# Two stacked transformer blocks with three-branch mixers and gated feed-forward layers

A Trainium2 kernel in Tile, and a series of changes to it. Each change is traced through the code, then its result is given.

Weights stream from DRAM as chunks of eight 128x128 blocks. Each chunk is loaded into `raw`, split into the high and low parts `wh` and `wl`, and handed out in packed order by `wtile` or `wchunk`. `mm3` forms each product from three TensorE matmuls (high by high and the two cross terms) that accumulate in one of four PSUM banks of tag `mm`. ScalarE and VectorE evacuate the banks into `[P, 2, T]` tiles of tag `s`, which has 45 slots, and side generators for attention, convolution, norms and the Fourier branch are advanced between chunks. The framework's dependency tracking and slot releases order the engines, and the packed order together with the Python call order decides which weight block each matmul receives.

## The inputs

The reference program's inputs, by name, type and shape:

~~~text
x: float32 [1, 256, 1024]
w_in: float32 [2, 1024, 6912]
attn_sinks: float32 [2, 8]
conv_w: float32 [2, 3, 512]
w_branch_a: float32 [2, 512, 1024]
w_branch_b: float32 [2, 512, 1024]
w_branch_c: float32 [2, 512, 1024]
w_out: float32 [2, 1024, 1024]
ln1_g: float32 [2, 1024]
ln1_b: float32 [2, 1024]
w_ffn_gate: float32 [2, 1024, 2816]
w_ffn_up: float32 [2, 1024, 2816]
w_ffn_down: float32 [2, 2816, 1024]
ln2_g: float32 [2, 1024]
ln2_b: float32 [2, 1024]
c_2: float32 [1, 1024]
ctx_2: float32 [1, 256, 1024]
c_ctx_2: float32 [1024]
w_ada_2: float32 [2, 1024, 9216]
b_ada_2: float32 [2, 9216]
g_ffn1_2: float32 [2, 1024]
w1_ffn1_2: float32 [2, 1024, 2816]
w3_ffn1_2: float32 [2, 1024, 2816]
w2_ffn1_2: float32 [2, 2816, 1024]
g_mix_2: float32 [2, 1024]
w_in_2: float32 [2, 1024, 1952]
w_dw_2: float32 [2, 31, 384]
b_dw_2: float32 [2, 384]
ln_g_conv_2: float32 [2, 384]
ln_b_conv_2: float32 [2, 384]
w_pw_conv_2: float32 [2, 384, 1024]
b_pw_conv_2: float32 [2, 1024]
g_qnorm_2: float32 [2, 384]
w_uq_2: float32 [2, 384, 768]
g_kvnorm_2: float32 [2, 256]
w_ukv_2: float32 [2, 256, 1024]
w_o_mla_2: float32 [2, 512, 1024]
w_fourier_2: float32 [2, 512, 1024]
b_fourier_2: float32 [2, 1024]
w_bgate_2: float32 [2, 1024, 3072]
b_bgate_2: float32 [2, 3072]
w_out_2: float32 [2, 1024, 1024]
g_ffn2_2: float32 [2, 1024]
w1_ffn2_2: float32 [2, 1024, 2816]
w3_ffn2_2: float32 [2, 1024, 2816]
w2_ffn2_2: float32 [2, 2816, 1024]
g_final_2: float32 [1024]
~~~

## The kernel

This version passes the check below. Parts that the changes do not touch are left out, as marked.

~~~python
import contextlib
import math
import numpy as np
import concourse.bass as bass
import concourse.tile as tile
from concourse import mybir
from concourse.masks import make_identity
F32 = mybir.dt.float32
F32R = mybir.dt.float32r
BF16 = mybir.dt.bfloat16
I32 = mybir.dt.int32
AF = mybir.ActivationFunctionType
ALU = mybir.AluOpType
AX = mybir.AxisListType
PSUM = bass.MemoryType.PSUM
P = 128
D = 1024
KD = D // P
T = 256
DEPTH = 2
NHID = 22
ALPHA = (2 * DEPTH) ** 0.25
NADA = 72
ADA = [2.6, 9, 2.4, 1.35, 1.2, 15, 8]
CONV_RATE = [1, 4, 3, 3]
APART = 4
ATTN_START = [2, 2]
BIG = 1.0e30
GROUPS = [(0, 4), (4, 10), (10, 16), (16, 22)]
EARLY = [(0, 2), (2, 4), (4, 6), (6, 12)]
GROUPS_E = [(0, 4), (4, 8), (8, 12), (12, 17), (17, 22)]
PERM_HEADS = [0, 4, 1, 5, 2, 6, 3, 7]
A_Q, A_K, A_V, B_H, B_B, B_C, C_Q, C_K, C_V, G_A, G_B, G_C = 0, 4, 5, 6, 10, 14, 18, 22, 26, 30, 38, 46
W1_G1 = [A_K, A_V, A_Q, A_Q + 1, A_Q + 2, A_Q + 3, C_Q, C_Q + 1]
W1_G2 = [C_K, C_K + 1, C_Q + 2, C_K + 2, C_Q + 3, C_K + 3]
Z_A, Z_G, Z_CQ, Z_CKV, Z_KR, Z_F = 0, 3, 6, 9, 11, 12
W2_G1 = [Z_CKV, Z_CKV + 1, Z_KR, Z_CQ, Z_CQ + 1, Z_CQ + 2, Z_G, Z_A]
W2_G2 = [Z_G + 1, Z_A + 1, Z_G + 2, Z_A + 2]
BRANCHES = (2, 0, 1)
def _tiles(w):
    k, m = w.shape
    return w.reshape(k // P, P, m // P, P).transpose(0, 2, 1, 3)
def _chunks(blocks):
    a = np.concatenate(blocks, axis=0)
    n = a.shape[0]
    return a.reshape(n // 8, 8, P, P).transpose(0, 2, 1, 3).reshape(n // 8, P, 8 * P)
def _km(t, ms, ks=None):
    ks = range(t.shape[0]) if ks is None else ks
    return np.stack([t[k, m] for k in ks for m in ms])
def _mk(t, ms, ks=None):
    ks = range(t.shape[0]) if ks is None else ks
    return np.stack([t[k, m] for m in ms for k in ks])
def _wo(t):
    return np.concatenate([_km(t, range(4)), _mk(t, range(4, KD))])
def _ffn_blocks(wg, wu, wd, outer, groups=GROUPS):
    tg, tu, td = _tiles(wg), _tiles(wu), _tiles(wd)
    out = []
    def gu(hs):
        return np.stack([t[k, h] for h in hs for t in (tg, tu) for k in range(KD)])
    def down(hs):
        return _mk(td, range(KD), hs)
# ... lines 62 to 69 left out
def _head_cols(w, perm):
    k, m = w.shape
    return w.reshape(k, m // 64, 64)[:, perm].reshape(k, m)
def _rope_perm():
    return np.array([8, 9, 10, 11, 12, 13, 14, 15, 0, 1, 2, 3, 4, 5, 6, 7,
                     24, 25, 26, 27, 28, 29, 30, 31, 16, 17, 18, 19, 20, 21, 22, 23])
# ... lines 76 to 122 left out
def _cols(v):
    return v.reshape(-1, P).T
# ... lines 125 to 129 left out
    def add(name, a):
        nonlocal n
        parts.append(a)
        at[name] = (n, a.shape[1])
        n += a.shape[1]
# ... lines 135 to 142 left out
def _tables():
# ... lines 144 to 146 left out
    for window in (P, T):
# ... lines 148 to 150 left out
        dist.append(np.where((d1 >= 0) & (d1 < window), d1, BIG))
    dist = np.concatenate(dist, axis=1).astype(np.float32)
    tok = np.arange(T)
    inv = 1.0 / (10000.0 ** (np.arange(8, dtype=np.float64) * 2.0 / 16))
    ar = (tok // 64)[:, None] * inv
    ac = (tok % 64)[:, None] * inv
    ang = np.concatenate([ar, ar, ac, ac], axis=-1).T
    sign = np.where((np.arange(32) % 16) < 8, -1.0, 1.0)[:, None]
    rope = np.zeros((P, T), np.float32)
    rope[64:96] = np.cos(ang)
    rope[96:] = np.sin(ang) * sign
    c = np.arange(P)
    a1 = 2.0 * np.pi * ((c[:, None] * c[None, :]) % P) / P
    a2 = 2.0 * np.pi * ((tok[:, None] * tok[None, :]) % T) / T
    norm = 1.0 / np.sqrt(T * P)
    half = np.concatenate([np.cos(a2)[:, :P + 1], -np.sin(a2)[:, 1:P]], axis=1) * norm
    dft = np.concatenate([np.cos(a1), np.sin(a1), half[:P], half[P:]], axis=1)
    return dist, rope, dft.astype(np.float32)
class Weights:
    def __init__(self, kb, dram, ahead_split, ahead_load):
        self.kb, self.dram, self.n = kb, dram, dram.shape[0]
        self.loaded = self.split = self.pos = 0
        self.raw, self.parts = {}, {}
        self.ahead_split, self.ahead_load = ahead_split, ahead_load
        self.hold = None
        self.guard, self.guarded = None, range(0)
    def load(self, upto):
        kb = self.kb
        while self.loaded < min(upto, self.n):
            c = self.loaded
            m = 1 if c < 2 else min(kb.CPD, self.n - c)
            raw = kb.sb.tile([P, kb.CPD, 1024], F32, tag="raw", bufs=kb.NRAW, name=f"raw{c}")
# ... lines 183 to 186 left out
    def do_split(self, upto):
        kb = self.kb
        while self.split < min(upto, self.n):
# ... lines 190 to 192 left out
            hi = kb.sb.tile([P, 8, P], F32R, tag="wh", bufs=kb.NSPLIT, name=f"wh{c}")
            lo = kb.sb.tile([P, 8, P], F32R, tag="wl", bufs=kb.NSPLIT, name=f"wl{c}")
# ... lines 195 to 214 left out
class Kernel:
    NRAW, NSPLIT, NS, NADA, CPD = 6, 6, 45, 2, 1
    def __init__(self, tc, sb, ps, aps, vec_at):
        self.tc, self.nc, self.sb, self.ps = tc, tc.nc, sb, ps
        self.aps, self.vec_at = aps, vec_at
        self.n = 0
        self.sides = []
        self.last_root = None
        self.ticks = 0
        self.ada_jobs, self.ada_next = [], 0.0
        self.cur, self.cur_i = None, 8
    def act(self, out, in_, func, bias=0.0, scale=1.0, accum_out=None):
        kw = {}
        if not (isinstance(bias, float) and bias == 0.0):
            kw["bias"] = bias
        if not (isinstance(scale, float) and scale == 1.0):
            kw["scale"] = scale
        if accum_out is not None:
            kw["accum_out"] = accum_out
        return self.nc.scalar.activation(out, in_, func, **kw)
    def tt(self, out, a, b, op):
        self.nc.vector.tensor_tensor(out, a, b, op)
    def stt(self, out, a, s, b, op0, op1):
        return self.nc.vector.scalar_tensor_tensor(out, a, s, b, op0, op1)
    def ts(self, out, a, s1, s2, op0, op1=None):
        if op1 is None:
            self.nc.vector.tensor_scalar(out, a, s1, None, op0)
        else:
            self.nc.vector.tensor_scalar(out, a, s1, s2, op0, op1)
    def slot(self, name, r=False, shape=(P, 2, T)):
        self.n += 1
        return self.sb.tile(list(shape), F32R if r else F32, tag="s", bufs=self.NS, name=f"{name}_{self.n}")
    def nn(self):
        self.n += 1
        return self.n
    def small(self, name, n=2):
        self.n += 1
        return self.sb.tile([P, n], F32, tag="small", bufs=24, name=f"{name}_{self.n}")
    def bank(self, tag, name):
        self.n += 1
        return self.ps.tile([P, 2, T], F32, tag=tag, bufs={"mm": 4, "at": 2}.get(tag, 1), name=f"{name}_{self.n}")
    def vec(self, name, l=0):
        a, n = self.vec_at[(name, l)]
        return self.vecs[:, a:a + n]
    def after_root(self):
        return self.tc.issue_after(self.last_root.ins) if self.last_root else contextlib.nullcontext()
# ... lines 261 to 269 left out
    def finish(self, side):
        if side in self.sides:
            self.sides.remove(side)
        for _ in side:
            pass
    def wtile(self):
        if self.cur_i == 8:
            if self.cur is not None:
                self.tick()
            self.cur, self.cur_i = self.w.get(), 0
        i = self.cur_i
        self.cur_i += 1
        return self.cur[0][:, i, :], self.cur[1][:, i, :]
# ... lines 283 to 287 left out
    def mm(self, out, a, b, start, stop):
        return self.nc.tensor.matmul(out, a, b, start=start, stop=stop)
    def mm3(self, out, a, b, start, stop):
        self.mm(out, a[0], b[0], start, False)
        self.mm(out, a[0], b[1], False, False)
        self.last_mm = self.mm(out, a[1], b[0], False, stop)
    def split_pair(self, name, src, scale=1.0):
        hi = self.slot(name + "h", True)
        lo = self.slot(name + "l", True)
        self.split_into(hi, lo, src, scale)
        return hi, lo
    def split_into(self, hi, lo, src, scale=1.0):
        self.act(hi, src, AF.Copy, scale=scale)
        if scale == 1.0:
# ... lines 302 to 304 left out
    def split_affine(self, hi, lo, src, bias):
        a = self.act(hi, src, AF.Identity, bias=bias)
        return a, self.stt(lo, src, bias, hi.bitcast(F32), ALU.add, ALU.subtract)
    def linear(self, nm, xs, ks, done, first_outer=0, name="mm"):
        i = 0
        if first_outer:
            banks = [self.bank("mm", name) for _ in range(first_outer // 2)]
            for kk, k in enumerate(ks):
                for m in range(first_outer):
                    w = self.wtile()
                    lastk = kk == len(ks) - 1
                    self.mm3(banks[m // 2][:, m % 2, :], w, xs[k], kk == 0 and m % 2 == 0, lastk and m % 2 == 1)
            for b in range(first_outer // 2):
                done(b, banks[b], 2)
            i = first_outer
        while i < nm:
            n = min(2, nm - i)
            bank = self.bank("mm", name)
            for j in range(n):
                for kk, k in enumerate(ks):
                    w = self.wtile()
                    self.mm3(bank[:, j, :], w, xs[k], kk == 0, kk == len(ks) - 1)
            done(i // 2, bank, n)
            i += n
    def linear_tiles(self, xs, ks, done, name="mm", outer=False, hold=False):
        if hold:
            self.w.hold = self.w.pos + -(-(KD * len(ks) - (8 - self.cur_i)) // 8) - 1
        if outer:
            banks = [self.bank("mm", name) for _ in range(2)]
            for kk, k in enumerate(ks):
                for m in range(4):
                    self.mm3(banks[m // 2][:, m % 2, :], self.wtile(), xs[k],
                             kk == 0 and m % 2 == 0, kk == len(ks) - 1 and m % 2 == 1)
            for m in range(4):
                done(m, banks[m // 2][:, m % 2, :])
        for m in range(4 if outer else 0, KD):
            if m % 2 == 0 or m >= KD - 2:
                bank = self.bank("mm", name)
            for kk, k in enumerate(ks):
                self.mm3(bank[:, m % 2, :], self.wtile(), xs[k], kk == 0, kk == len(ks) - 1)
            if m >= KD - 2:
                done(m, bank[:, m % 2, :])
            elif m % 2:
                for j in range(2):
                    done(m - 1 + j, bank[:, j, :])
    def rsqrt(self, nv, n=2, keep=False):
# ... lines 351 to 354 left out
        if keep:
            y = self.sb.tile([P, n], F32, tag="root", bufs=2, name=f"root_{self.nn()}")
# ... lines 357 to 377 left out
    def spread(self, out, v):
        for b in range(2):
            self.nc.tensor.transpose(out[:, b * P:(b + 1) * P], v[:, b:b + 1].to_broadcast([P, P]), self.ident)
    def setup(self):
# ... lines 382 to 386 left out
            nc.sync.dma_start(self.xs_raw[j], a["x"][:, 2 * j:2 * j + 2, :])
            self.w.load(j + 1)
        nv = a["vecs"].shape[1]
        self.vecs = sb.tile([P, nv], F32, name="vecs")
        self.ident = sb.tile([P, P], F32, name="ident")
        self.ones768 = sb.tile([P, P], F32, name="ones768")
        nc.gpsimd.memset(self.ones768, 1.0 / 768)
        make_identity(nc, self.ident)
        nc.sync.dma_start(self.vecs, a["vecs"])
        self.dist = sb.tile([P, 2, 384], F32, name="dist")
        nc.sync.dma_start(self.dist, a["dist"].rearrange("p (a b) -> p a b", a=2))
        self.rope = sb.tile([P, T], F32, name="rope")
        self.dft_h = sb.tile([P, 768], F32R, name="dft_h")
        self.dft_l = sb.tile([P, 768], F32R, name="dft_l")
        self.cb = sb.tile([P, 2, D], F32, name="cb")
        nc.sync.dma_start(self.cb[:, 0, :], a["c"].partition_broadcast(P))
        nc.sync.dma_start(self.cb[:, 1, :], a["c_ctx"].partition_broadcast(P))
        self.mods = sb.tile([P, DEPTH, 2, NADA], F32, name="mods")
        self.convpad = sb.tile([P, 3, T + 32], F32, name="convpad")
        nc.gpsimd.memset(self.convpad, 0.0)
        self.cpad = [sb.tile([P, T + 2], F32, name=f"cpad{j}") for j in range(2)]
        for j in range(2):
            nc.gpsimd.memset(self.cpad[j], 0.0)
    def setup_late(self):
        nc = self.nc
        nc.scalar.dma_start(self.rope, self.aps["rope"])
        d = [self.slot("dft") for _ in range(2)]
        for j in range(2):
            n = min(512, 768 - 512 * j)
            f = d[j].rearrange("p a b -> p (a b)")[:, :n]
            nc.scalar.dma_start(f, self.aps["dft"][:, 512 * j:512 * j + n])
            self.split_into(self.dft_h[:, 512 * j:512 * j + n], self.dft_l[:, 512 * j:512 * j + n], f)
    def ada_plan(self, l, lo, hi, every, wait=None):
        def job(c):
            def run():
                raw = self.sb.tile([P, 1024], F32, tag="ada", bufs=self.NADA, name=f"ada{l}_{c}")
                with self.tc.issue_after(self.w.last_load.ins):
                    self.nc.sync.dma_start(raw, self.aps["w_ada"][l, c])
                for s in range(2):
                    if s == 1 and l == DEPTH - 1 and c >= 40:
                        continue
                    junk = self.sb.tile([P, 1024], BF16, tag="junk", bufs=1, name=f"junk{l}_{c}_{s}")
# ... lines 429 to 433 left out
        if not self.ada_jobs:
            self.ada_next = self.ticks + (every if wait is None else wait)
        if l == 0 and lo == 0:
            def silu():
# ... lines 438 to 441 left out
    def ada_flush(self, key):
        while self.ada_jobs and self.ada_jobs[0][0] < key:
            self.ada_jobs.pop(0)[2]()
# ... lines 445 to 448 left out
    def ada_ready(self, l, i):
        n0, n1 = 3 * i * KD, (3 * i + 2) * KD
        self.ada_flush((l, n1))
        for s in range(2):
# ... lines 453 to 456 left out
            am = self.sb.tile([P, KD], F32, tag=f"am{s}{i}", name=f"am{l}_{s}{i}")
# ... lines 458 to 460 left out
    def ada_gate(self, l, i):
        n0, n1 = (3 * i + 2) * KD, (3 * i + 3) * KD
        self.ada_flush((l, n1))
        for s in range(2):
# ... lines 465 to 467 left out
            if i != 1:
                hg = self.sb.tile([P, KD], F32, tag=f"hg{s}{i}", name=f"hg{l}_{s}{i}")
# ... lines 470 to 472 left out
    def layer_vectors(self, l):
        hb = self.sb.tile([P, 24], F32, tag="hbg", name=f"hbg{l}")
        self.ts(hb, self.vec("b_bgate_2", l), 0.5, None, ALU.mult)
        self.hbg = hb
        wd = self.sb.tile([P, 93], F32, tag="wdw", name=f"wdw{l}")
        self.ts(wd, self.vec("w_dw_2", l), 0.5, None, ALU.mult)
        self.wdw = wd
        lb = self.sb.tile([P, 3], F32, tag="hlb", name=f"hlb{l}")
        self.ts(lb, self.vec("ln_b_conv_2", l), 0.5, None, ALU.mult)
        self.hlb = lb
    def ffn_act(self, name, bank, tmp, j):
        t = tmp[:, j, :]
        self.act(t, bank[:, 0, :], AF.Silu)
        self.tt(t, t, bank[:, 1, :], ALU.mult)
    def ffn_single(self, name, xs, outer, add, before_last=lambda: None):
        mid = {}
        def gu(hs, first_outer=0):
            state = {}
            def done(i, bank, n):
                if i % 2 == 0:
                    state["t"] = self.slot(name + "m")
                self.ffn_act(name, bank, state["t"], i % 2)
                if i % 2 == 1:
                    hi, lo = self.split_pair(name + "mid", state["t"])
                    for j in range(2):
                        mid[hs[i - 1 + j]] = (hi[:, j, :], lo[:, j, :])
            self.linear(2 * len(hs), xs, range(KD), done, first_outer, name)
        def down(hs, last):
            self.linear_tiles(mid, hs, lambda m, psum: add(m, psum, last), name + "d")
        g = [list(range(a, b)) for a, b in GROUPS]
        if outer == 4:
            gu(g[0], 8)
        else:
            gu(g[0][:2], 4)
            gu(g[0][2:], 4)
        gu(g[1])
        down(g[0], False)
        gu(g[2])
        down(g[1], False)
        gu(g[3])
        before_last()
        down(g[2], False)
        down(g[3], True)
    def ffn_both(self, name, us, add, ctx_done=lambda: None):
        mid = {}
        def act(hs, i, bg, bu):
            t = self.slot(name + "m")
            self.act(t, bg, AF.Silu)
            self.tt(t, t, bu, ALU.mult)
            mid[hs[i]] = self.split_pair(name + "mid", t)
        def prod(out, w, x, start, stop):
            f = out.rearrange("p a b -> p (a b)")
            self.mm3(f, w, tuple(p.rearrange("p a b -> p (a b)") for p in x), start, stop)
        def gu_outer(hs):
            ws = []
            ts = [self.slot(name + "m") for _ in hs]
            for s in (1, 0):
                banks = [self.bank("mm", name) for _ in hs]
                n = 0
                for k in range(KD):
# ... lines 533 to 543 left out
        def gu_outer_shared(hs):
# ... lines 545 to 548 left out
            for i in range(len(hs)):
                act(hs, i, banks[2 * i], banks[2 * i + 1])
        def gu(hs):
            for i in range(len(hs)):
                b = [self.bank("mm", name) for _ in range(2)]
                for m in range(2):
                    for k in range(KD):
                        prod(b[m], self.wtile(), us[k], k == 0, k == KD - 1)
                act(hs, i, *b)
        def down(hs, last):
            apart = APART if last else KD
            for m in range(apart):
                b = self.bank("mm", name + "d")
                for j, k in enumerate(hs):
                    prod(b, self.wtile(), mid[k], j == 0, j == len(hs) - 1)
                for s in (1, 0):
                    add(s, m, b[:, s, :], last)
            ws = []
            for s in (1, 0):
                n = 0
                for m in range(apart, KD):
                    b = self.bank("mm", name + "d")
                    for j, k in enumerate(hs):
                        if s == 1:
                            ws.append(self.wtile())
                        self.mm3(b[:, s, :], ws[n], tuple(p[:, s, :] for p in mid[k]), j == 0, j == len(hs) - 1)
                        n += 1
                    add(s, m, b[:, s, :], last)
                if s == 1 and last:
                    ctx_done()
# ... lines 579 to 588 left out
    def early_chunks(self, n):
        a, b = EARLY[n]
        return 2 * (b - a)
    def early_tiles(self, n):
        a, b = EARLY[n]
        return [(self.sb.tile([P, 2, T], F32, tag="em", bufs=3, name=f"em_{self.nn()}"),
                 self.slot("emh", True), self.slot("eml", True)) for _ in range(a, b, 2)]
    def ffn_early(self, n, tiles):
# ... lines 597 to 599 left out
        def done(i, bank, _):
            t, hi, lo = tiles[i // 2]
            self.ffn_act("e", bank, t, i % 2)
            if i % 2 == 1:
                self.split_into(hi, lo, t)
                for j in range(2):
                    self.early[hs[i - 1 + j]] = (hi[:, j, :], lo[:, j, :])
        self.linear(2 * len(hs), self.uc, range(KD), done, 0, "e")
    def ffn_rest(self, name, us, uc, add, ctx_done):
        mid = {}, self.early
        xs = us, uc
        state = [{}, {}]
        def act(s, h, bank):
            st = state[s]
            if h % 2 == 0:
                st["t"] = self.slot(name + "m")
            self.ffn_act(name, bank, st["t"], h % 2)
            if h % 2 == 1:
                hi, lo = self.split_pair(name + "mid", st["t"])
                for j in range(2):
                    mid[s][h - 1 + j] = (hi[:, j, :], lo[:, j, :])
        def gu(hs):
            for h in hs:
                ss = (0,) if h < EARLY[-1][1] else (0, 1)
                banks = [self.bank("mm", name) for _ in ss]
                for m in range(2):
                    for k in range(KD):
                        w = self.wtile()
                        for s in ss:
                            self.mm3(banks[s][:, m, :], w, xs[s][k], k == 0, k == KD - 1)
                for s in ss:
                    act(s, h, banks[s])
        def down(hs, last):
            apart = APART if last else KD
            for m in range(apart):
                b = self.bank("mm", name + "d")
                for j, k in enumerate(hs):
                    w = self.wtile()
                    for s in (1, 0):
                        self.mm3(b[:, s, :], w, mid[s][k], j == 0 and s == 1, j == len(hs) - 1 and s == 0)
                for s in (1, 0):
                    add(s, m, b[:, s, :], last)
            ws = []
            for s in (1, 0):
                n = 0
                for m in range(apart, KD):
                    b = self.bank("mm", name + "d")
                    for j, k in enumerate(hs):
                        if s == 1:
                            ws.append(self.wtile())
                        self.mm3(b[:, s, :], ws[n], mid[s][k], j == 0, j == len(hs) - 1)
                        n += 1
                    add(s, m, b[:, s, :], last)
                if s == 1 and last:
                    ctx_done()
# ... lines 655 to 664 left out
    def layer_norm_begin(self):
        self.ln = {"r": [self.slot("r") for _ in range(4)]}
    def layer_norm_add(self, m, psum, scale_x):
        ln = self.ln
        d = ln["r"][m // 2][:, m % 2, :]
# ... lines 670 to 698 left out
        if m >= 6:
            self.tt(d, r, ln["s"][:, 0, :], ALU.subtract)
            q = ln["q67"][:, m - 6, :]
            self.act(q, d, AF.Square)
            if m == 6:
                self.tt(q, q, ln["q"][:, 0, :], ALU.add)
    def layer_norm_end(self, gname, bname, l, xs, last, fill):
        ln = self.ln
        v, dl, d2 = self.small("v"), self.small("dl"), self.small("d2")
        sd = self.colsum([ln["r"][3][:, j, :] for j in range(2)], "pv")
        self.ts(dl, sd, 1.0 / D, None, ALU.mult)
        self.tt(d2, dl, dl, ALU.mult)
        sq = self.colsum([ln["q67"][:, j, :] for j in range(2)])
        self.stt(v, sq, -1.0 / D, d2, ALU.mult, ALU.add)
        y = self.rsqrt(v)
        b = self.bank("at", "lnb")
        self.spread(b[:, 1, :], dl)
        self.spread(b[:, 0, :], y)
        g, bb = self.vec(gname, l), self.vec(bname, l)
        his = [self.slot("xh", True) for _ in range(4)] if xs is not None else None
        los = [self.slot("xl", True) for _ in range(4)] if xs is not None else None
        for k in range(KD):
            d = ln["r"][k // 2][:, k % 2, :]
            self.tt(d, d, b[:, 1, :], ALU.subtract)
            self.stt(d, d, g[:, k:k + 1], b[:, 0, :], ALU.mult, ALU.mult)
            if xs is not None:
                hi, lo = his[k // 2][:, k % 2, :], los[k // 2][:, k % 2, :]
                a = self.split_affine(hi, lo, d, bb[:, k:k + 1])
                xs.append((hi, lo))
                if k == 0:
                    self.w.guard, self.w.guarded = a, range(self.w.pos + 1, self.w.pos + fill)
            self.nc.gpsimd.tensor_scalar(d, d, bb[:, k:k + 1], 1.0 if last else ALPHA, ALU.add, ALU.mult)
        res = ln["r"]
        self.ln = None
        return res
    def softmax_step(self, kind, h, logits, cols, l):
        d = self.dist[:, kind, :]
        n = 8 * kind + h
        slope = 2.0 ** (-8.0 * (n + 1) / 16)
        scale = 0.125
        z = self.slot("z").rearrange("p a b -> p (a b)")[:, :384]
        self.stt(z, d, -slope / scale, logits, ALU.mult, ALU.add)
        mx, nb, sm, rc = self.small("mx"), self.small("nb"), self.small("sm"), self.small("rc")
        self.nc.vector.tensor_reduce(mx[:, 0:1], z[:, :P], AX.X, ALU.max)
        self.nc.vector.tensor_reduce(mx[:, 1:2], z[:, P:], AX.X, ALU.max)
        if kind == 0:
            sink = self.vec("sinks", l)[:, h:h + 1]
            self.ts(nb, mx, scale, sink, ALU.mult, ALU.max)
            self.ts(nb, nb, -1.0, None, ALU.mult)
        else:
            self.ts(nb, mx, -scale, None, ALU.mult)
# ... lines 750 to 797 left out
    def mixer1(self, l, xs, xa):
# ... lines 799 to 821 left out
        self.sides.append(side_a)
        def g2(i, bank, n):
            t = self.slot("qk")
            if i % 2:
                self.act(t, bank, AF.Copy)
            else:
                self.nc.vector.tensor_copy(t, bank)
            for j in range(2):
                keep[W1_G2[2 * i + j]] = t[:, j, :]
        self.linear(6, xs, range(KD), g2, 0, "g2")
        banks = [self.bank("mm", "cv") for _ in range(2)]
        for k in range(0, KD, 2):
            wh, wl = self.wchunk()
            for kk in range(2):
                for tb in range(2):
                    o = banks[tb].rearrange("p a b -> p (a b)")
                    xh, xl = (x[:, tb * P:(tb + 1) * P] for x in xs[k + kk])
                    rh, rl = (w[:, 4 * kk:4 * kk + 4, :].rearrange("p a b -> p (a b)") for w in (wh, wl))
                    first, last = k + kk == 0, k + kk == KD - 1
                    self.mm(o, xh, rh, first, False)
                    self.mm(o, xh, rl, False, False)
                    self.mm(o, xl, rh, False, last)
        vc = [self.slot("vc") for _ in range(2)]
        for tb in range(2):
            self.act(vc[tb], banks[tb], AF.Copy)
        vcs = [t.rearrange("p a b -> p (a b)") for t in vc]
        yc = [[self.slot("ych", True) for _ in range(2)], [self.slot("ycl", True) for _ in range(2)]]
        heads = [(h, h // 2, 64 * (h % 2), h // 2, 64 * h, h // 2, 64 * (h % 2)) for h in range(8)]
        side_c = self.attn1(1, l, heads, [keep[C_Q + j] for j in range(4)],
# ... lines 851 to 855 left out
        def conv(j, h, c, b):
            hs = self.slot("bh")
            self.act(hs[:, 0, :], h, AF.Copy)
            u = self.cpad[j % 2]
            self.tt(u[:, 2:], hs[:, 0, :], c, ALU.mult)
# ... lines 861 to 865 left out
            self.stt(y, u[:, 0:T], cw[:, j:j + 1], y, ALU.mult, ALU.add)
            self.tt(y, y, b, ALU.mult)
            if j % 2 == 1:
                hi, lo = self.split_pair("yb", st["y"])
                yb[0].append(hi)
                yb[1].append(lo)
        got = []
        def gb(i, bank, n):
            got.extend(bank[:, j, :] for j in range(2))
            while len(got) >= 3:
                conv(st.setdefault("j", 0), *got[:3])
                st["j"] += 1
                del got[:3]
        self.linear(12, xs, range(KD), gb, 0, "b")
        gates = []
        def gg(i, bank, n):
            t = self.slot("gate")
            self.act(t, bank, AF.Tanh, scale=0.5)
            gates.append(t)
        self.linear(24, xs, range(KD), gg, 0, "g")
        self.finish(side_a)
        self.finish(side_c)
        xs.clear()
        if l == 0:
            self.first_side = self.ctx_first()
            self.sides.append(self.first_side)
        ops = {}
        for b, y in enumerate((ya, yb, yc)):
            for k in range(4):
                ops[4 * b + k] = (y[0][k // 2][:, k % 2, :], y[1][k // 2][:, k % 2, :])
        ms, parts = [], []
        cur = {}
        def br(i, bank):
            g = gates[i]
            self.stt(g, g, 1.0, bank, ALU.add, ALU.mult)
            parts.extend(g[:, j, :] for j in range(2))
            while len(parts) >= 3:
                m = len(ms)
                if m % 2 == 0:
                    cur["t"] = self.slot("mg")
# ... lines 906 to 924 left out
    def block1(self):
# ... lines 926 to 939 left out
        for l in range(DEPTH):
# ... lines 941 to 947 left out
            self.layer_norm_begin()
            def add(m, psum, last, xa=xa):
                x = xa[m // 2][:, m % 2, :]
                if last:
                    self.layer_norm_add(m, psum, x)
                else:
                    self.tt(x, x, psum, ALU.add)
            last = l == DEPTH - 1
            def before_last():
                if last:
                    self.ada_gate(0, 0)
# ... lines 959 to 966 left out
    def rms_begin(self, s):
        self.rms[s] = {"n": 0}
# ... lines 969 to 985 left out
    def rms_root(self, s, nfeat, eps=1e-6, keep=False):
        r = self.rms.pop(s)
        st = self.colsum([r[x] for x in ("q", "last") if x in r])
        v = self.small("v")
        self.ts(v, st, -1.0 / nfeat, -eps, ALU.mult, ALU.add)
        return self.rsqrt(v, keep=keep)
    def ada_apply(self, s, i, h, b, hi, lo, ks=range(KD)):
        am, sh = self.amul[(s, i)], self.mod[(s, "sh", i)]
        for k in ks:
            t = self.sb.tile([P, T], F32, tag="an", bufs=3, name=f"an_{self.nn()}")
            self.stt(t, h[k // 2][:, k % 2, :], am[:, k:k + 1], b, ALU.mult, ALU.mult)
            self.split_affine(hi[k], lo[k], t, sh[:, k:k + 1])
            if k:
                self.w.catch_up()
    def rms_all(self, s):
        self.rms_begin(s)
        for k in range(KD):
            self.rms_add(s, self.h[s][k // 2][:, k % 2, :], k == KD - 1)
    def pair_operands(self, name):
        hs = [self.slot(name + "h", True) for _ in range(4)]
        ls = [self.slot(name + "l", True) for _ in range(4)]
        return [t[:, j, :] for t in hs for j in range(2)], [t[:, j, :] for t in ls for j in range(2)]
    def both_operands(self, name):
        hs = [self.slot(name + "h", True) for _ in range(KD)]
        ls = [self.slot(name + "l", True) for _ in range(KD)]
        return hs, ls
    def ffn2_add(self, i, h, track):
        def add(s, m, psum, last):
            x = h[s][m // 2][:, m % 2, :]
            self.stt(x, psum, self.hgt[(s, i)][:, m:m + 1], x, ALU.mult, ALU.add)
            if last and s in track:
                self.rms_add(s, x, m == KD - 1)
        return add
    def low_norm(self, name, src, nk, g, nfeat, key):
        self.rms[key] = {"n": 0}
# ... lines 1021 to 1036 left out
    def copy(self, i, out, in_):
        if i % 2:
            self.act(out, in_, AF.Copy)
        else:
            self.nc.vector.tensor_copy(out, in_)
    def token_products(self, banks, xs, first, last):
        wh, wl = self.wchunk()
        for k, x in enumerate(xs):
            for tb, bank in enumerate(banks):
                o = bank.rearrange("p a b -> p (a b)")
                xh, xl = (t[:, tb * P:(tb + 1) * P] for t in x)
                rh, rl = (w[:, 4 * k:4 * k + 4, :].rearrange("p a b -> p (a b)") for w in (wh, wl))
                self.mm(o, xh, rh, first and k == 0, False)
                self.mm(o, xh, rl, False, False)
                self.last_mm = self.mm(o, xl, rh, False, last and k == 1)
# ... lines 1052 to 1074 left out
    def rope_rows(self, out, src):
# ... lines 1076 to 1081 left out
        self.tt(out[64:96, :, :], out[64:96, :, :], t[64:96, :n, :], ALU.add)
    def key_nope(self, j, psum, kt):
        self.act(kt[j][0:64, 0, :], psum[0:64, :], AF.Copy)
        self.act(kt[j][0:64, 1, :], psum[64:128, :], AF.Copy)
# ... lines 1086 to 1137 left out
    def conv_side(self, l, ready, out):
        acc = [self.slot("cva") for _ in range(2)]
        a = [acc[0][:, 0, :], acc[0][:, 1, :], acc[1][:, 0, :]]
        n = 0
        for j in range(3):
            while len(ready) <= j:
                yield
            for tap in range(31):
                x = self.convpad[:, j, tap + 1:tap + 1 + T]
                w = self.wdw[:, 3 * tap + j:3 * tap + j + 1]
                if tap == 0:
                    self.ts(a[j], x, w, self.vec("b_dw_2", l)[:, j:j + 1], ALU.mult, ALU.add)
                else:
                    self.stt(a[j], x, w, a[j], ALU.mult, ALU.add)
                n += 1
                if n >= self.conv_rate:
                    n = 0
                    yield
        q = [self.slot("cvq") for _ in range(2)]
        self.tt(q[0][:, 0, :], a[0], a[1], ALU.add)
        st = self.colsum([q[0][:, 0, :], a[2]])
        mu = self.small("mu")
        self.ts(mu, st, 1.0 / 384, None, ALU.mult)
        yield
        b = self.bank("st", "cmu")[:, 0, :]
        self.spread(b, mu)
        for j in range(3):
            self.tt(a[j], a[j], b, ALU.subtract)
        self.act(q[0], acc[0], AF.Square)
        self.act(q[1][:, 0, :], acc[1][:, 0, :], AF.Square)
        yield
        self.tt(q[0][:, 0, :], q[0][:, 0, :], q[0][:, 1, :], ALU.add)
        st = self.colsum([q[0][:, 0, :], q[1][:, 0, :]])
        v = self.small("v")
        self.ts(v, st, -1.0 / 384, -1e-6, ALU.mult, ALU.add)
        y = self.rsqrt(v)
        yield
        b = self.bank("st", "crs")[:, 0, :]
        self.spread(b, y)
        g, lb = self.vec("ln_g_conv_2", l), self.vec("ln_b_conv_2", l)
        for j in range(3):
            self.stt(a[j], a[j], g[:, j:j + 1], b, ALU.mult, ALU.mult)
            th = q[j // 2][:, j % 2, :]
            self.act(th, a[j], AF.Tanh, bias=self.hlb[:, j:j + 1], scale=0.5)
            self.ts(a[j], a[j], lb[:, j:j + 1], None, ALU.add)
            self.stt(a[j], th, 1.0, a[j], ALU.add, ALU.mult)
            if j % 2 == 0:
                hi, lo = self.slot("cvh", True), self.slot("cvl", True)
            self.split_into(hi[:, j % 2, :], lo[:, j % 2, :], a[j], 0.5)
            out.append((hi[:, j % 2, :], lo[:, j % 2, :]))
        yield
# ... lines 1189 to 1217 left out
    def mixer2(self, l, s, us, h, kctx, vctx, before_out, after_first=lambda: None):
# ... lines 1219 to 1221 left out
        ready, conv = [], []
        def conv_in(j, tg, ta):
            t = self.slot("tg")
            ready.append(j)
            self.act(t[:, 0, :], tg, AF.Tanh, scale=0.5)
            self.stt(self.convpad[:, j, 16:16 + T], t[:, 0, :], 1.0, ta, ALU.add, ALU.mult)
        kt = [self.slot("kt") for _ in range(4)]
        def g1(i, bank, n):
            if i < 3:
                t = self.slot("lowf")
                self.act(t, bank, AF.Copy)
                for j in range(2):
                    src[W2_G1[2 * i + j]] = t[:, j, :]
                if i == 1:
                    state["kr"] = t
            else:
                conv_in(0, bank[:, 0, :], bank[:, 1, :])
        self.linear(8, us, range(KD), g1, 8, "z")
        self.sides.append(self.low_norm("ckv", [src[Z_CKV + k] for k in range(2)], 2,
                                        self.vec("g_kvnorm_2", l), 256, "ckv"))
        self.sides.append(self.low_norm("cq", [src[Z_CQ + k] for k in range(3)], 3,
                                        self.vec("g_qnorm_2", l), 384, "cq"))
        self.conv_rate = CONV_RATE[2 * s]
        self.key_rope(state["kr"][:, 0:1, :], kt, lat)
        side_c = self.conv_side(l, ready, conv)
        self.sides.append(side_c)
        after_first()
        def g2(i, bank, n):
            conv_in(i + 1, bank[:, 0, :], bank[:, 1, :])
        self.linear(4, us, range(KD), g2, 0, "z2")
        banks = [self.bank("mm", "zf") for _ in range(2)]
        for k in range(0, KD, 2):
            self.token_products(banks, us[k:k + 2], k == 0, k == KD - 2)
        zf = [self.split_pair("zf", b) for b in banks]
        src.clear()
        state.clear()
        four = []
        side_f = self.fourier_side(zf, four)
        self.sides.append(side_f)
        vs = self.kv_values(self.lows["ckv"])
        q = []
        at = [[self.slot("ath", True) for _ in range(2)], [self.slot("atl", True) for _ in range(2)]]
        keys = [kctx, kt] if lat else [kt]
        vals = vctx + vs if lat else vs
        side_a = self.attn2(q, keys, vals, at, ATTN_START[s])
        self.sides.append(side_a)
        self.conv_rate = 1
        for hp in range(4):
            b = self.bank("mm", "kn")
            for k in range(2):
                self.mm3(b[:, 0, :], self.wtile(), self.lows["ckv"][k], k == 0, k == 1)
            self.key_nope(hp, b[:, 0, :], kt)
            b = self.bank("mm", "q")
# ... lines 1275 to 1286 left out
        gates = []
        def gg(i, bank, n):
            t = self.slot("gate2")
            for j in range(2):
# ... lines 1291 to 1322 left out
        gates.clear()
        def wo(m, psum):
            x = h[m // 2][:, m % 2, :]
            self.stt(x, psum, self.hgt[(s, 1)][:, m:m + 1], x, ALU.mult, ALU.add)
# ... lines 1327 to 1335 left out
        return kt, vs
    def ctx_keys(self, l, us):
        kt = [self.slot("ktc") for _ in range(4)]
        src, vs = [], []
        def done(i, bank, n):
            t = self.slot("lowc")
            self.copy(i, t[:, :n, :], bank[:, :n, :])
            src.append(t)
# ... lines 1344 to 1389 left out
    def root_side(self, s):
# ... lines 1391 to 1393 left out
        yield
    def h_root(self, s):
        return self.rms_spread(self.roots.pop(s) if s in self.roots else self.rms_root(s, D))
    def norm_both(self, s, i):
        self.ada_apply(s, i, self.h[s], self.h_root(s), *([t[:, s, :] for t in x] for x in self.u))
    def normed(self, s, i):
        hi, lo = self.pair_operands("w")
        self.ada_apply(s, i, self.h[s], self.h_root(s), hi, lo)
        return list(zip(hi, lo))
    def block2(self, h_lat):
# ... lines 1404 to 1406 left out
        for l in range(DEPTH):
# ... lines 1408 to 1434 left out
            def lat_norm():
                got["x"] = self.normed(0, 1)
# ... lines 1437 to 1443 left out
            def ctx_norm():
                self.u = self.both_operands("u")
                self.norm_both(1, 2)
            if not last:
                self.sides.append(self.root_side(1))
            self.mixer2(l, 0, got.pop("x"), h[0], kctx, vctx, (lambda: None) if last else ctx_norm, rest)
            del kctx, vctx, rest
            if not last:
                self.ada_plan(1, 0, 24, ADA[2])
                self.norm_both(0, 2)
                us = list(zip(*self.u))
                self.u = None
                def next_ctx():
                    self.ada_ready(1, 0)
                    self.u = self.both_operands("u")
                    self.norm_both(1, 0)
                for s in range(2):
                    self.rms_begin(s)
                self.ffn_both(f"b{l}", us, self.ffn2_add(2, h, (0, 1)), next_ctx)
                del us
            else:
                us = self.normed(0, 2)
                add = self.ffn2_add(2, h, (0,))
                self.rms_begin(0)
                self.ffn_single("c", us, 2, lambda m, psum, last: add(0, m, psum, last))
        y = self.rms_root(0, D)
        g = self.vec("g_final_2", 0)
        banks = [[self.bank("mm", "tr") for _ in range(2)] for _ in range(2)]
        for k in range(KD):
            if k % 2 == 0:
                t = self.slot("hg")
            self.act(t[:, k % 2, :], h[0][k // 2][:, k % 2, :], AF.Copy, scale=g[:, k:k + 1])
            for b in range(2):
                o = banks[b][k // 4].rearrange("p a b -> p (a b)")[:, (k % 4) * P:(k % 4 + 1) * P]
                self.nc.tensor.transpose(o, t[:, k % 2, b * P:(b + 1) * P], self.ident)
        for j in range(2):
            for b in range(2):
                t = self.slot("out")
                if b:
                    self.act(t, banks[b][j], AF.Copy, scale=y[:, b:b + 1])
                else:
                    self.ts(t, banks[b][j], y[:, b:b + 1], None, ALU.mult)
                self.nc.sync.dma_start(self.aps["out"][b * P:(b + 1) * P, j * 512:(j + 1) * 512],
                                       t.rearrange("p a b -> p (a b)"))
def build(tc, aps, vec_at):
    with tc.tile_pool(name="sb", bufs=1) as sb, tc.tile_pool(name="ps", bufs=1, space=PSUM) as ps:
# ... lines 1490 to 1494 left out
def _feature_major(a):
    return np.ascontiguousarray(a.T.reshape(KD, P, T).transpose(1, 0, 2))
def kernel(**inputs):
# ... lines 1498 to 1518 left out
    for name, a in arrays.items():
        aps[name[3:-5]] = nc.dram_tensor(name, a.shape, mybir.dt.from_np(a.dtype), kind="ExternalInput").ap()
    aps["out"] = nc.dram_tensor("out_0_dram", (T, D), F32, kind="ExternalOutput").ap()
# ... lines 1522 to 1527 left out
~~~

## The check

Each version is built for the chip and then run in the instruction-level simulator with its race detector on. The run must end, and the outputs must be finite and agree with the reference within bounds. A version can fail by a data race (a PSUM bank conflict among them), a semaphore race, a deadlock, NaN or inf, wrong values, a read of memory that it has not written, or a refusal by the build. The simulator fills memory that was never written with NaN and refuses most reads of bytes that still belong to an earlier tile. Tile gives a tile its slot at its first write; tiles of one tag take their slots in the order in which the code first writes them, while other ready work may be reordered; a deadlock over slots is found when the kernel is built.

## Change 1, to the kernel above

~~~diff
--- before.py
+++ after.py
@@ -35,7 +35,7 @@
 W1_G2 = [C_K, C_K + 1, C_Q + 2, C_K + 2, C_Q + 3, C_K + 3]
 Z_A, Z_G, Z_CQ, Z_CKV, Z_KR, Z_F = 0, 3, 6, 9, 11, 12
 W2_G1 = [Z_CKV, Z_CKV + 1, Z_KR, Z_CQ, Z_CQ + 1, Z_CQ + 2, Z_G, Z_A]
-W2_G2 = [Z_G + 1, Z_A + 1, Z_G + 2, Z_A + 2]
+W2_G2 = [Z_G + 1, Z_A + 1, Z_G + 2, Z_A + 2, Z_F, Z_F + 1, Z_F + 2, Z_F + 3]
 BRANCHES = (2, 0, 1)
 def _tiles(w):
     k, m = w.shape
@@ -497,6 +497,30 @@
                     for j in range(2):
                         mid[hs[i - 1 + j]] = (hi[:, j, :], lo[:, j, :])
             self.linear(2 * len(hs), xs, range(KD), done, first_outer, name)
+        def half(psum, k):
+            w, x = self.wtile(), xs[k]
+            wide = lambda: self.mm(psum.rearrange("p a b -> p (a b)"), w[0], x[2], k == 0, k == KD - 1)
+            if k == 0:
+                wide()
+            self.last_mm = self.mm(psum[:, 0, :], w[1], x[0], False, False)
+            if k:
+                self.last_mm = wide()
+        def gu_wide(hs):
+            for i in range(len(hs)):
+                if i % 2 == 0:
+                    t, u = self.slot(name + "m"), self.slot(name + "u")
+                for o in (t, u):
+                    bank = self.bank("mm", name)
+                    for k in range(KD):
+                        half(bank, k)
+                    self.act(o[:, i % 2, :], bank[:, 1, :], AF.Copy)
+                    self.tt(o[:, i % 2, :], bank[:, 0, :], o[:, i % 2, :], ALU.add)
+                self.act(t[:, i % 2, :], t[:, i % 2, :], AF.Silu)
+                if i % 2:
+                    self.tt(t, t, u, ALU.mult)
+                    hi, lo = self.split_pair(name + "mid", t)
+                    for j in range(2):
+                        mid[hs[i - 1 + j]] = (hi[:, j, :], lo[:, j, :])
         def down(hs, last):
             self.linear_tiles(mid, hs, lambda m, psum: add(m, psum, last), name + "d")
         g = [list(range(a, b)) for a, b in GROUPS]
@@ -505,11 +529,12 @@
         else:
             gu(g[0][:2], 4)
             gu(g[0][2:], 4)
-        gu(g[1])
+        more = gu_wide if len(xs[0]) == 3 else gu
+        more(g[1])
         down(g[0], False)
-        gu(g[2])
+        more(g[2])
         down(g[1], False)
-        gu(g[3])
+        more(g[3])
         before_last()
         down(g[2], False)
         down(g[3], True)
@@ -715,16 +740,15 @@
         self.spread(b[:, 1, :], dl)
         self.spread(b[:, 0, :], y)
         g, bb = self.vec(gname, l), self.vec(bname, l)
-        his = [self.slot("xh", True) for _ in range(4)] if xs is not None else None
-        los = [self.slot("xl", True) for _ in range(4)] if xs is not None else None
         for k in range(KD):
             d = ln["r"][k // 2][:, k % 2, :]
             self.tt(d, d, b[:, 1, :], ALU.subtract)
             self.stt(d, d, g[:, k:k + 1], b[:, 0, :], ALU.mult, ALU.mult)
             if xs is not None:
-                hi, lo = his[k // 2][:, k % 2, :], los[k // 2][:, k % 2, :]
+                x = self.slot("x2", True)
+                hi, lo = x[:, 0, :], x[:, 1, :]
                 a = self.split_affine(hi, lo, d, bb[:, k:k + 1])
-                xs.append((hi, lo))
+                xs.append((hi, lo, x.rearrange("p a b -> p (a b)")))
                 if k == 0:
                     self.w.guard, self.w.guarded = a, range(self.w.pos + 1, self.w.pos + fill)
             self.nc.gpsimd.tensor_scalar(d, d, bb[:, k:k + 1], 1.0 if last else ALPHA, ALU.add, ALU.mult)
@@ -835,7 +859,7 @@
             for kk in range(2):
                 for tb in range(2):
                     o = banks[tb].rearrange("p a b -> p (a b)")
-                    xh, xl = (x[:, tb * P:(tb + 1) * P] for x in xs[k + kk])
+                    xh, xl = (x[:, tb * P:(tb + 1) * P] for x in xs[k + kk][:2])
                     rh, rl = (w[:, 4 * kk:4 * kk + 4, :].rearrange("p a b -> p (a b)") for w in (wh, wl))
                     first, last = k + kk == 0, k + kk == KD - 1
                     self.mm(o, xh, rh, first, False)
~~~

The change adds 512-column matmuls to `ffn_single` through `half`, pairs high and low operands in `layer_norm_end`, and appends four `Z_F` entries to `W2_G2`. Two things are to be checked: whether each narrow matmul in `half` adds onto columns that the bank's opening matmul has written, and whether the weight stream packed with `W2_G2` matches what `mixer2` takes.

In `half`, `wide()` at `k == 0` runs first, with start set over all 512 fp32 columns of the bank. The Trainium skill's page "PSUM — Partial Sum Buffer" says that such a matmul clears the bank's written bits and sets those of its columns, and that one without the flag adds where the bit is set. The narrow matmul with `w[1]` therefore adds onto columns 0 to 255. This place holds.

`W2_G2` lists output tiles of eight blocks, one chunk each. `mixer2` takes four of them in `self.linear(4, us, range(KD), g2, 0, "z2")`, then four chunks in `token_products`, which reads `w[:, 4 * k:4 * k + 4, :]` as four `Z_F` tiles of one `k`. The old list has no `Z_F`, so those chunks are packed by code that the diff leaves alone.

Eight entries put four more chunks into the stream. `token_products` takes them, each one tile's eight `k`, as two `k` of four tiles. Every later chunk then arrives at least four late, so later projections use foreign weights and the output is finite but wrong.

Verdict: it gives wrong values.

Result: the version gave wrong values.

~~~text
output 0 (1, 256, 1024): relative error 1.308e+00 (under 2e-2 is asked for); farthest at (0, 138, 744): -33.968223571777344 for 31.629777908325195
~~~

## Change 2, to the kernel above

~~~diff
--- before.py
+++ after.py
@@ -326,6 +326,19 @@
                     self.mm3(bank[:, j, :], w, xs[k], kk == 0, kk == len(ks) - 1)
             done(i // 2, bank, n)
             i += n
+    def wide_tile(self, out, xs, name):
+        bank = self.bank("mm", name)
+        def wide(k):
+            self.last_mm = self.mm(bank.rearrange("p a b -> p (a b)"), w[0], xs[k][2], k == 0, k == KD - 1)
+        for k in range(KD):
+            w = self.wtile()
+            if k == 0:
+                wide(k)
+            self.last_mm = self.mm(bank[:, 0, :], w[1], xs[k][0], False, False)
+            if k:
+                wide(k)
+        self.act(out, bank[:, 1, :], AF.Copy)
+        self.tt(out, bank[:, 0, :], out, ALU.add)
     def linear_tiles(self, xs, ks, done, name="mm", outer=False, hold=False):
         if hold:
             self.w.hold = self.w.pos + -(-(KD * len(ks) - (8 - self.cur_i)) // 8) - 1
@@ -497,6 +510,18 @@
                     for j in range(2):
                         mid[hs[i - 1 + j]] = (hi[:, j, :], lo[:, j, :])
             self.linear(2 * len(hs), xs, range(KD), done, first_outer, name)
+        def gu_wide(hs):
+            for i in range(len(hs)):
+                if i % 2 == 0:
+                    t, u = self.slot(name + "m"), self.slot(name + "u")
+                for o in (t, u):
+                    self.wide_tile(o[:, i % 2, :], xs, name)
+                self.act(t[:, i % 2, :], t[:, i % 2, :], AF.Silu)
+                if i % 2:
+                    self.tt(t, t, u, ALU.mult)
+                    hi, lo = self.split_pair(name + "mid", t)
+                    for j in range(2):
+                        mid[hs[i - 1 + j]] = (hi[:, j, :], lo[:, j, :])
         def down(hs, last):
             self.linear_tiles(mid, hs, lambda m, psum: add(m, psum, last), name + "d")
         g = [list(range(a, b)) for a, b in GROUPS]
@@ -505,11 +530,12 @@
         else:
             gu(g[0][:2], 4)
             gu(g[0][2:], 4)
-        gu(g[1])
+        more = gu_wide if len(xs[0]) == 3 else gu
+        more(g[1])
         down(g[0], False)
-        gu(g[2])
+        more(g[2])
         down(g[1], False)
-        gu(g[3])
+        more(g[3])
         before_last()
         down(g[2], False)
         down(g[3], True)
@@ -715,16 +741,15 @@
         self.spread(b[:, 1, :], dl)
         self.spread(b[:, 0, :], y)
         g, bb = self.vec(gname, l), self.vec(bname, l)
-        his = [self.slot("xh", True) for _ in range(4)] if xs is not None else None
-        los = [self.slot("xl", True) for _ in range(4)] if xs is not None else None
         for k in range(KD):
             d = ln["r"][k // 2][:, k % 2, :]
             self.tt(d, d, b[:, 1, :], ALU.subtract)
             self.stt(d, d, g[:, k:k + 1], b[:, 0, :], ALU.mult, ALU.mult)
             if xs is not None:
-                hi, lo = his[k // 2][:, k % 2, :], los[k // 2][:, k % 2, :]
+                x = self.slot("x2", True)
+                hi, lo = x[:, 0, :], x[:, 1, :]
                 a = self.split_affine(hi, lo, d, bb[:, k:k + 1])
-                xs.append((hi, lo))
+                xs.append((hi, lo, x.rearrange("p a b -> p (a b)")))
                 if k == 0:
                     self.w.guard, self.w.guarded = a, range(self.w.pos + 1, self.w.pos + fill)
             self.nc.gpsimd.tensor_scalar(d, d, bb[:, k:k + 1], 1.0 if last else ALPHA, ALU.add, ALU.mult)
@@ -835,7 +860,7 @@
             for kk in range(2):
                 for tb in range(2):
                     o = banks[tb].rearrange("p a b -> p (a b)")
-                    xh, xl = (x[:, tb * P:(tb + 1) * P] for x in xs[k + kk])
+                    xh, xl = (x[:, tb * P:(tb + 1) * P] for x in xs[k + kk][:2])
                     rh, rl = (w[:, 4 * kk:4 * kk + 4, :].rearrange("p a b -> p (a b)") for w in (wh, wl))
                     first, last = k + kk == 0, k + kk == KD - 1
                     self.mm(o, xh, rh, first, False)
@@ -1005,6 +1030,9 @@
         hs = [self.slot(name + "h", True) for _ in range(4)]
         ls = [self.slot(name + "l", True) for _ in range(4)]
         return [t[:, j, :] for t in hs for j in range(2)], [t[:, j, :] for t in ls for j in range(2)]
+    def wide_operands(self, name):
+        ts = [self.slot(name, True) for _ in range(KD)]
+        return [t[:, 0, :] for t in ts], [t[:, 1, :] for t in ts], [t.rearrange("p a b -> p (a b)") for t in ts]
     def both_operands(self, name):
         hs = [self.slot(name + "h", True) for _ in range(KD)]
         ls = [self.slot(name + "l", True) for _ in range(KD)]
@@ -1462,7 +1490,9 @@
                 self.ffn_both(f"b{l}", us, self.ffn2_add(2, h, (0, 1)), next_ctx)
                 del us
             else:
-                us = self.normed(0, 2)
+                hi, lo, both = self.wide_operands("w2")
+                self.ada_apply(0, 2, h[0], self.h_root(0), hi, lo)
+                us = list(zip(hi, lo, both))
                 add = self.ffn2_add(2, h, (0,))
                 self.rms_begin(0)
                 self.ffn_single("c", us, 2, lambda m, psum, last: add(0, m, psum, last))
~~~

The change pairs each operand's high and low halves in one tile, in `layer_norm_end` and `wide_operands`, and gives `ffn_single` a `gu_wide` path built on `wide_tile`. Two things are to be checked: whether the start flag in `wide_tile` opens both halves of `bank` before the narrow matmul adds, and whether tag `s` has slots enough for `gu_wide`'s extra tile `u`.

`bank` is 512 fp32 columns, one 2 KiB PSUM bank, and `xs[k][2]` holds `hi` in columns 0 to 255 and `lo` in 256 to 511. At `k == 0`, `wide(k)` precedes the narrow matmul and has start set over all 512 columns. The Trainium skill's page "PSUM — Partial Sum Buffer" states that this clears the bank's written bits, sets those of the written columns, and that later matmuls without the flag add there. Half 0 collects `w[0]` and `w[1]` times `hi`, half 1 `w[0]` times `lo`; their sum is the three products of `mm3`.

In `gu_wide`, `t` and `u` hold two slots per pair of hidden tiles. The last reader of `u` is `self.tt(t, t, u, ALU.mult)`, and `split_pair` writes `hi` from that result. The pair's peak is `t`, `hi` and `lo`, three slots, with `u` already free; `gu` has the same peak of three. Eight `x2` replace four `xh` and four `xl`, and `wide_operands` takes the eight that `pair_operands` takes. Demand on the 45 slots does not rise.

Verdict: it passes the check.

Result: the version passed the check.

## Change 3, on top of change 2

~~~diff
--- before.py
+++ after.py
@@ -326,19 +326,6 @@
                     self.mm3(bank[:, j, :], w, xs[k], kk == 0, kk == len(ks) - 1)
             done(i // 2, bank, n)
             i += n
-    def wide_tile(self, out, xs, name):
-        bank = self.bank("mm", name)
-        def wide(k):
-            self.last_mm = self.mm(bank.rearrange("p a b -> p (a b)"), w[0], xs[k][2], k == 0, k == KD - 1)
-        for k in range(KD):
-            w = self.wtile()
-            if k == 0:
-                wide(k)
-            self.last_mm = self.mm(bank[:, 0, :], w[1], xs[k][0], False, False)
-            if k:
-                wide(k)
-        self.act(out, bank[:, 1, :], AF.Copy)
-        self.tt(out, bank[:, 0, :], out, ALU.add)
     def linear_tiles(self, xs, ks, done, name="mm", outer=False, hold=False):
         if hold:
             self.w.hold = self.w.pos + -(-(KD * len(ks) - (8 - self.cur_i)) // 8) - 1
@@ -510,12 +497,24 @@
                     for j in range(2):
                         mid[hs[i - 1 + j]] = (hi[:, j, :], lo[:, j, :])
             self.linear(2 * len(hs), xs, range(KD), done, first_outer, name)
+        def half(psum, k):
+            w, x = self.wtile(), xs[k]
+            wide = lambda: self.mm(psum.rearrange("p a b -> p (a b)"), w[0], x[2], k == 0, k == KD - 1)
+            if k == 0:
+                wide()
+            self.last_mm = self.mm(psum[:, 0, :], w[1], x[0], False, False)
+            if k:
+                self.last_mm = wide()
         def gu_wide(hs):
             for i in range(len(hs)):
                 if i % 2 == 0:
                     t, u = self.slot(name + "m"), self.slot(name + "u")
                 for o in (t, u):
-                    self.wide_tile(o[:, i % 2, :], xs, name)
+                    bank = self.bank("mm", name)
+                    for k in range(KD):
+                        half(bank, k)
+                    self.act(o[:, i % 2, :], bank[:, 1, :], AF.Copy)
+                    self.tt(o[:, i % 2, :], bank[:, 0, :], o[:, i % 2, :], ALU.add)
                 self.act(t[:, i % 2, :], t[:, i % 2, :], AF.Silu)
                 if i % 2:
                     self.tt(t, t, u, ALU.mult)
@@ -1030,9 +1029,6 @@
         hs = [self.slot(name + "h", True) for _ in range(4)]
         ls = [self.slot(name + "l", True) for _ in range(4)]
         return [t[:, j, :] for t in hs for j in range(2)], [t[:, j, :] for t in ls for j in range(2)]
-    def wide_operands(self, name):
-        ts = [self.slot(name, True) for _ in range(KD)]
-        return [t[:, 0, :] for t in ts], [t[:, 1, :] for t in ts], [t.rearrange("p a b -> p (a b)") for t in ts]
     def both_operands(self, name):
         hs = [self.slot(name + "h", True) for _ in range(KD)]
         ls = [self.slot(name + "l", True) for _ in range(KD)]
@@ -1490,9 +1486,7 @@
                 self.ffn_both(f"b{l}", us, self.ffn2_add(2, h, (0, 1)), next_ctx)
                 del us
             else:
-                hi, lo, both = self.wide_operands("w2")
-                self.ada_apply(0, 2, h[0], self.h_root(0), hi, lo)
-                us = list(zip(hi, lo, both))
+                us = self.normed(0, 2)
                 add = self.ffn2_add(2, h, (0,))
                 self.rms_begin(0)
                 self.ffn_single("c", us, 2, lambda m, psum, last: add(0, m, psum, last))
~~~

The change replaces `wide_tile` with a local `half` inside `ffn_single`, removes `wide_operands`, and gives the last FFN of `block2` its operands from `normed` again. Two things are to be checked: whether `more` selects a path that suits the two-item entries from `normed`, and whether `half` issues the matmuls of each bank with start and stop flags that keep every partial sum.

`normed` returns `list(zip(hi, lo))`, two items per `k`, so in `block2` the test `len(xs[0]) == 3` is false and `more` is `gu`. Its `linear` hands each entry to `mm3`, which reads `b[0]` and `b[1]`. In `block1`, `layer_norm_end` appends `(hi, lo, x.rearrange("p a b -> p (a b)"))`, so `more` is `gu_wide` and `x[2]` exists. Each list meets the path that fits its entries.

`half` takes one block per `k`, and its lambda runs inside the same call, so it uses that call's `w`, `x` and `k`. A bank receives sixteen matmuls: wide then narrow at `k` 0, narrow then wide at `k` 1 to 7. Start is set only on the first, over all 512 columns, and stop only on the last.

By the Trainium skill's page "PSUM — Partial Sum Buffer", the fifteen matmuls without start add where the first set the bits, and none of them clears any. The Copy of half 1 and the add of half 0 then read full sums, and the FFN's values stand.

Verdict: it passes the check.

Result: the version passed the check.

## Change 4, on top of change 2

~~~diff
--- before.py
+++ after.py
@@ -1274,13 +1274,13 @@
         side_c = self.conv_side(l, ready, conv)
         self.sides.append(side_c)
         after_first()
+        zf = []
         def g2(i, bank, n):
-            conv_in(i + 1, bank[:, 0, :], bank[:, 1, :])
-        self.linear(4, us, range(KD), g2, 0, "z2")
-        banks = [self.bank("mm", "zf") for _ in range(2)]
-        for k in range(0, KD, 2):
-            self.token_products(banks, us[k:k + 2], k == 0, k == KD - 2)
-        zf = [self.split_pair("zf", b) for b in banks]
+            if i < 2:
+                conv_in(i + 1, bank[:, 0, :], bank[:, 1, :])
+            else:
+                zf.append(self.split_pair("zf", bank))
+        self.linear(8, us, range(KD), g2, 0, "z2")
         src.clear()
         state.clear()
         four = []
@@ -1490,9 +1490,7 @@
                 self.ffn_both(f"b{l}", us, self.ffn2_add(2, h, (0, 1)), next_ctx)
                 del us
             else:
-                hi, lo, both = self.wide_operands("w2")
-                self.ada_apply(0, 2, h[0], self.h_root(0), hi, lo)
-                us = list(zip(hi, lo, both))
+                us = self.normed(0, 2)
                 add = self.ffn2_add(2, h, (0,))
                 self.rms_begin(0)
                 self.ffn_single("c", us, 2, lambda m, psum, last: add(0, m, psum, last))
~~~

The change computes `zf` in `mixer2` through `g2` and an eight-tile `linear` call instead of `token_products`, and returns the last FFN of `block2` to `normed`. Two things are to be checked: whether the packed order of the `Z_F` weights is the order in which `linear` takes them, and whether `zf` has the token and feature layout that `fourier_side` reads.

`token_products` reads a chunk as `w[:, 4 * k:4 * k + 4, :]`: blocks 0 to 3 are the four `Z_F` tiles for one `k`, blocks 4 to 7 the same tiles for the next. The diff leaves the packing alone. `linear` takes eight successive blocks as `k` 0 to 7 of one output tile. For `Z_F` tile j it gets chunk j, whose block k is input tile 2j + k // 4 and output tile k % 4. Tile 0 thus multiplies `us[1]` by a block made for input 0 and output tile 1. Both readings use four chunks, so the later weights stay aligned.

In the version it starts from, `token_products` makes `xh`, 128 tokens of `us`, the stationary operand, so each bank of `zf` has tokens on partitions and 512 features along the row. `linear` makes the weights stationary, which puts features on partitions and 256 tokens along the row. `fourier_side` is unedited and gets this transposed layout.

The wrong blocks come first, since they enter the matmuls before `split_pair` stores anything. The shapes agree at `[P, 2, T]`, so the Fourier branch is finite and wrong.

Verdict: it gives wrong values.

Result: the version gave wrong values.

~~~text
output 0 (1, 256, 1024): relative error 3.040e-01 (under 2e-2 is asked for); farthest at (0, 238, 312): -6.543323040008545 for 11.390323638916016
~~~

## Change 5, on top of change 3

~~~diff
--- before.py
+++ after.py
@@ -163,8 +163,9 @@
     a1 = 2.0 * np.pi * ((c[:, None] * c[None, :]) % P) / P
     a2 = 2.0 * np.pi * ((tok[:, None] * tok[None, :]) % T) / T
     norm = 1.0 / np.sqrt(T * P)
-    half = np.concatenate([np.cos(a2)[:, :P + 1], -np.sin(a2)[:, 1:P]], axis=1) * norm
-    dft = np.concatenate([np.cos(a1), np.sin(a1), half[:P], half[P:]], axis=1)
+    dft = np.concatenate(
+        [np.cos(a1), np.sin(a1)]
+        + [(f * norm)[b * P:(b + 1) * P] for f in (np.cos(a2), -np.sin(a2)) for b in range(2)], axis=1)
     return dist, rope, dft.astype(np.float32)
 class Weights:
     def __init__(self, kb, dram, ahead_split, ahead_load):
@@ -396,8 +397,8 @@
         self.dist = sb.tile([P, 2, 384], F32, name="dist")
         nc.sync.dma_start(self.dist, a["dist"].rearrange("p (a b) -> p a b", a=2))
         self.rope = sb.tile([P, T], F32, name="rope")
-        self.dft_h = sb.tile([P, 768], F32R, name="dft_h")
-        self.dft_l = sb.tile([P, 768], F32R, name="dft_l")
+        self.dft_h = sb.tile([P, 1280], F32R, name="dft_h")
+        self.dft_l = sb.tile([P, 1280], F32R, name="dft_l")
         self.cb = sb.tile([P, 2, D], F32, name="cb")
         nc.sync.dma_start(self.cb[:, 0, :], a["c"].partition_broadcast(P))
         nc.sync.dma_start(self.cb[:, 1, :], a["c_ctx"].partition_broadcast(P))
~~~

The change makes `_tables` emit full cosine and sine blocks for the token transform and widens `dft_h` and `dft_l` from 768 to 1280 columns. Two things are to be checked: whether `setup_late` writes every column of `dft_h` and `dft_l` that is later read, and whether the columns that `fourier_side` reads hold the coefficients its arithmetic assumes.

`setup_late` loads `n = min(512, 768 - 512 * j)` columns for `j` 0 and 1, 512 and then 256, so columns 0 to 767 of `dft_h` and `dft_l` are written and 768 to 1279 are not. `fourier_side` is unedited and was served by 768-column tiles in the version it starts from, so its reads end at column 767. Every column that it reads is written.

In that version, columns 256 to 511 are `half[:P]`: the cosines of frequencies 0 to 128, then `-np.sin(a2)[:, 1:P]`, 127 columns. Columns 512 to 767 repeat this for tokens 128 to 255. Now columns 256 to 511 hold all 256 cosines for tokens 0 to 127, and 512 to 767 those for tokens 128 to 255. The sine blocks begin at column 768 and are never loaded.

The first 129 columns of each block agree. In the other 127, where `fourier_side` takes minus the sine of frequencies 1 to 127, it finds cosines of frequencies 129 to 255, which equal those of 127 down to 1. The transform's sine part is lost and the output is wrong.

Verdict: it gives wrong values.

Result: the version gave wrong values.

~~~text
output 0 (1, 256, 1024): relative error 2.223e-01 (under 2e-2 is asked for); farthest at (0, 153, 218): 12.408561706542969 for -0.6871678233146667
~~~
